# # One streaming step of two modulated layers, a hybrid attention and state-space layer and a gated convolution layer

A Trainium2 kernel in Tile, and a series of changes to it. Each change is traced through the code, then its result is given.

The kernel keeps 256 prompt and 64 sample tokens side by side as 320 columns and streams weights through `block`, which loads a block, splits it into high and low F32R halves on the scalar and vector engines, and queues three matmuls per entry in `jobs`. Layer 0 begins before its modulation is complete: `PIECES` runs the first 24 units over slices of the contraction while `ada_pe` and the generator `ada_side` produce the `mod[0]` blocks that `modulate` needs for the next slice. The generators in `tasks` (attention, time steps, state-space groups) and the side generator are advanced by `tick` between groups of matmuls. Buffers come from tagged pools, among them 21 slots of tag `G`, 18 of tag `S`, three each of `w`, `wh`, `wl` and `mm`, and a single `ada` slot. The semaphores are generated from the recorded reads and writes, and tiles of one tag get their slots in the order of their first writes in the code.

## The inputs

The reference program's inputs, by name, type and shape:

~~~text
x_prompt: float32 [1, 256, 2048]
x_sample: float32 [1, 64, 2048]
c_prompt: float32 [1, 2048]
c_sample: float32 [1, 2048]
cache_k: float32 [1, 1, 128, 8, 64]
cache_v: float32 [1, 1, 128, 8, 64]
state_conv_a: float32 [1, 1, 3, 3072]
state_ssm: float32 [1, 1, 32, 64, 128]
state_conv_c: float32 [1, 1, 2, 4096]
w_ada: float32 [2, 2048, 6144]
b_ada: float32 [2, 6144]
norm_pre: float32 [2, 2048]
norm_post: float32 [2, 2048]
w_in_even: float32 [1, 2048, 10272]
conv_a_w: float32 [1, 4, 3072]
conv_a_b: float32 [1, 3072]
dt_bias: float32 [1, 32]
a_log: float32 [1, 32]
d_skip: float32 [1, 32]
norm_ssm: float32 [1, 2048]
sinks: float32 [1, 32]
w_out_even: float32 [1, 4096, 2048]
w_in_odd: float32 [1, 2048, 16384]
conv_c_w: float32 [1, 3, 4096]
w_out_odd: float32 [1, 4096, 2048]
~~~

## The kernel

This version passes the check below. Parts that the changes do not touch are left out, as marked.

~~~python
from contextlib import ExitStack
import concourse.bass as bass
import concourse.tile as tile
from concourse import mybir
from concourse.masks import make_identity
from concourse._compat import with_exitstack
F32 = mybir.dt.float32
F32R = mybir.dt.float32r
I32 = mybir.dt.int32
AF = mybir.ActivationFunctionType
ALU = mybir.AluOpType
AX = mybir.AxisListType
PSUM = bass.MemoryType.PSUM
D = 2048
KT = D // 128
TP, TS = 256, 64
T = TP + TS
NH = 32
NEG = -1.0e30
EPS = 1e-6
LOOK = 2
SPE = 18
AHEAD = 3
RATE_A, RATE_B, RATE_C, RATE_D = 0.55, 0.2, 0.6, 0.14
SEGS = ((0, 0, TP), (1, TP, T))
@with_exitstack
def hybrid_stream_step(ctx: ExitStack, tc: tile.TileContext, i, o):
    nc = tc.nc
    V, S, G, PE = nc.vector, nc.scalar, nc.gpsimd, nc.tensor
    const = ctx.enter_context(tc.tile_pool(name="const", bufs=1))
    wp = ctx.enter_context(tc.tile_pool(name="wp", bufs=3))
    act = ctx.enter_context(tc.tile_pool(name="act", bufs=21))
    psm = ctx.enter_context(tc.tile_pool(name="psm", bufs=3, space=PSUM))
    pss = ctx.enter_context(tc.tile_pool(name="pss", bufs=4, space=PSUM))
    psa = ctx.enter_context(tc.tile_pool(name="psa", bufs=1, space=PSUM))
    dram = ctx.enter_context(tc.tile_pool(name="dram", bufs=1, space=bass.MemoryType.DRAM))
    wk = ctx.enter_context(tc.tile_pool(name="wk", bufs=2))
    ev = ExitStack()
    sp = [ev.enter_context(tc.tile_pool(name="spe", bufs=SPE)), 512]
    def gtile(name, dt=F32):
        return act.tile([128, 4, T], dt, tag="G", name=name)
    def stile(shape, name):
        t = sp[0].tile([128, sp[1]], F32, tag="S", name=name)
        n = 1
        for d in shape[1:]:
            n *= d
        t = t[:, 0:n]
        if len(shape) == 3:
            t = t.rearrange("p (a b) -> p a b", a=shape[1])
        return t[0 : shape[0]]
    def mmps(name):
        return psm.tile([128, T], F32, tag="mm", name=name)
    def sps(shape, name):
        return pss.tile(shape, F32, tag="sm", name=name)
    def load(name, ap, pool=None, eng=None):
        t = (pool or const).tile(list(ap.shape), F32, name=name)
        (eng or nc.sync).dma_start(t, ap)
        return t
# ... lines 59 to 62 left out
    w0 = [act.tile([128, 4, 256], F32, tag="G", name=f"w0_{n}") for n in range(8)]
    for n in range(4):
        nc.sync.dma_start(w0[n], i["wada0"][n])
    early = [wp.tile([128, 16, 128], F32, tag="w", name=f"early{n}") for n in range(2)]
# ... lines 67 to 74 left out
    ident = const.tile([128, 128], F32, name="ident")
    make_identity(nc, ident)
    ones = const.tile([128, 128], F32, name="ones")
    V.memset(ones, 1.0)
    tri = const.tile([128, 128], F32, name="tri")
    G.affine_select(tri, ones, pattern=[[1, 128]], base=0, channel_multiplier=-1, compare_op=ALU.is_ge, fill=0.0)
    cs = const.tile([128, KT, 32], F32, name="cs")
    V.memset(cs, 0.0)
    S.activation(cs[:, :, 0:2], cT, AF.Silu)
    es = const.tile([128, 2, 32], F32, name="es")
    V.memset(es, 0.0)
    for s in range(2):
        V.memset(es[:, s, s : s + 1], 1.0)
    jobs, tasks, wait = [], [], [0]
    side = {"gen": None, "rate": 0.0, "due": 0.0}
    def tick():
        if side["gen"]:
            side["due"] += side["rate"]
            while side["due"] >= 1.0:
                side["due"] -= 1.0
                if next(side["gen"], None) is None:
                    side["gen"] = None
                    break
        if tasks:
            wait[0] -= 1
            if wait[0] <= 0:
                step()
    def step():
        w = next(tasks[0], None)
        if w is None:
            tasks.pop(0)
            w = 1
        wait[0] = w
    def run():
        for _ in jobs.pop(0)():
            tick()
    def flush():
        while jobs:
            run()
    def finish_tasks():
        while tasks:
            step()
    def finish_side():
        while side["gen"] and next(side["gen"], None) is not None:
            pass
        side["gen"] = None
    def split(dst_h, dst_l, src):
        S.activation(dst_h, src, AF.Copy)
        V.tensor_tensor(dst_l, src, dst_h.bitcast(F32), op=ALU.subtract)
    def block(src, name, entries, h):
        if early:
            w = early.pop(0)
        else:
            w = wp.tile([128, 16, 128], F32, tag="w", name=name)
            nc.sync.dma_start(w[:, 0 : len(entries), :], src)
        for hf in range(len(entries) // 8):
            wh = wp.tile([128, 8, 128], F32R, tag="wh", name=f"{name}h{hf}")
            wl = wp.tile([128, 8, 128], F32R, tag="wl", name=f"{name}l{hf}")
            split(wh, wl, w[:, 8 * hf : 8 * hf + 8, :])
            def mm(wh=wh, wl=wl, part=entries[8 * hf : 8 * hf + 8]):
                for n, (get, kt, st, en, then) in enumerate(part):
                    ps = get()
                    xh, xl = h[0][kt // 4][:, kt % 4, :], h[1][kt // 4][:, kt % 4, :]
                    PE.matmul(ps, lhsT=wh[:, n, :], rhs=xh, start=st, stop=False)
                    PE.matmul(ps, lhsT=wh[:, n, :], rhs=xl, start=False, stop=False)
                    PE.matmul(ps, lhsT=wl[:, n, :], rhs=xh, start=False, stop=en)
                    if then:
                        then(ps)
                    if n % 4 == 3:
                        yield
            jobs.append(mm)
            while len(jobs) > LOOK:
                run()
    def once(name, make=mmps):
        got = []
        def get():
            if not got:
                got.append(make(name))
            return got[0]
        return get
    def unit(src, name, h, then):
        get = once("p" + name)
        block(src, "w" + name, [(get, k, k == 0, k == 15, then if k == 15 else None) for k in range(16)], h)
    def pair(src, name, h, k0, then):
        en = []
        for n in range(2):
            get = once(f"p{name}{n}")
            en += [(get, k0 + k, k == 0, k == 7, then[n] if k == 7 else None) for k in range(8)]
        block(src, "w" + name, en, h)
    mod = [const.tile([128, 3, KT, 2], F32, name=f"mod{l}") for l in range(2)]
    ada_ps = {}
    def ada_pe(l, b, sub, make=None, end=True, raw=None):
        if sub == 0:
            ada_ps[b] = make(f"adap{b}")[:, 0:128] if make else psa.tile([128, 128], F32, tag="ada", name=f"adap{l}_{b}")
        ps = ada_ps[b]
        w = raw
        if raw is None:
            w = wp.tile([128, 4, 512], F32, tag="w", name=f"adaw{l}_{b}_{sub}")
            nc.sync.dma_start(w, i["wada"][l, b, sub])
        for k in range(4):
            kt = 4 * sub + k
            for q in range(4):
                PE.matmul(ps[32 * q : 32 * q + 32, :], lhsT=cs[:, kt, :],
                          rhs=(w[k] if raw else w[:, k, :])[:, 128 * q : 128 * q + 128],
                          start=kt == 0, stop=kt == 15)
        if sub == 3 and end:
            ada_end(l, b, ps)
    def ada_side(blocks):
        kts = [(l, b, kt) for l, b in blocks for kt in range(16)]
        raw = {}
        def fetch(n):
            if n < len(kts):
                l, b, kt = kts[n]
                raw[n] = stile([128, 512], f"adas{l}_{b}_{kt}")
                nc.sync.dma_start(raw[n], i["wada"][l, b, kt // 4, :, kt % 4, :])
        for n in range(AHEAD):
            fetch(n)
        yield 1
        acc = None
        for n, (l, b, kt) in enumerate(kts):
            fetch(n + AHEAD)
            w = raw.pop(n)
            if kt == 0:
                acc = [stile([128, 512], f"adac{l}_{b}_{s}") for s in range(2)]
            for s in range(2):
                c = cs[:, kt, s : s + 1]
                if kt == 0:
                    V.tensor_scalar(acc[s], w, c, None, op0=ALU.mult)
                else:
                    V.scalar_tensor_tensor(acc[s], w, c, acc[s], op0=ALU.mult, op1=ALU.add)
            if kt == 15:
                ps = psa.tile([128, 128], F32, tag="ada", name=f"adap{l}_{b}")
                for s in range(2):
                    for q in range(4):
                        PE.matmul(ps[32 * q : 32 * q + 32, :], lhsT=es[:, s, :],
                                  rhs=acc[s][:, 128 * q : 128 * q + 128], start=s == 0, stop=s == 1)
                ada_end(l, b, ps)
            yield 1
    def ada_end(l, b, ps, one=None):
        row = wk.tile([128, 128], F32, tag="arow", name=f"adar{l}_{b}_{one}")
# ... lines 215 to 238 left out
    TB = ((0, 0, 128), (128, 0, 128), (192, 64, 64))
    def rstd(ps, n, name, table=False):
        v = wk.tile([128, 3], F32, tag="rv", name=name + "v")
        vh = wk.tile([128, 3], F32, tag="rh", name=name + "h")
        y = wk.tile([128, 3], F32, tag="ry", name=name + "y")
        t = wk.tile([128, 3], F32, tag="rt", name=name + "t")
        V.tensor_scalar(v, ps, 1.0 / n, EPS, op0=ALU.mult, op1=ALU.add)
        V.tensor_scalar(vh, ps, -0.5 / n, -0.5 * EPS, op0=ALU.mult, op1=ALU.add)
        if table:
            S.activation(t, v, AF.Sqrt)
            V.reciprocal(y, t)
        else:
            V.tensor_scalar(t.bitcast(I32), v.bitcast(I32), 1, None, op0=ALU.logical_shift_right)
            V.tensor_scalar(y.bitcast(I32), t.bitcast(I32), -1.0, float(0x5F3759DF), op0=ALU.mult, op1=ALU.add)
        for _ in range(1 if table else 3):
            V.tensor_tensor(t, y, y, op=ALU.mult)
            V.tensor_tensor(t, t, vh, op=ALU.mult)
            V.scalar_tensor_tensor(y, t, 1.5, y, op0=ALU.add, op1=ALU.mult)
        dg = wk.tile([128, 3, 128], F32, tag="dg", name=name + "d", bufs=1)
        pb = sps([128, T], name + "b")
        for b, (t0, c0, n_) in enumerate(TB):
            V.tensor_scalar(dg[:, b, :], ident, y[:, b : b + 1], None, op0=ALU.mult)
            PE.matmul(pb[:, t0 + c0 : t0 + c0 + n_], lhsT=ones, rhs=dg[:, b, c0 : c0 + n_], start=True, stop=True)
        return pb
    def by_token(acc, name, one):
        ps = sps([128, 3], name)
        for b, (t0, _, _) in enumerate(TB):
            PE.matmul(ps[:, b : b + 1], lhsT=acc[:, t0 : t0 + 128], rhs=one, start=True, stop=True)
        return ps
    def sumsq(acc, t, first, name):
        sq = stile([128, T], name)
        S.activation(sq, t, AF.Square)
        if first:
            V.tensor_copy(acc, sq)
        else:
            V.tensor_tensor(acc, acc, sq, op=ALU.add)
    def modulate(xt, rs, l, k0, nk, h):
        for kt in range(k0, k0 + nk):
            g, k = kt // 4, kt % 4
            if k == 0:
                h[0].append(gtile(f"hh{l}_{g}", F32R))
                h[1].append(gtile(f"hl{l}_{g}", F32R))
            t = stile([128, T], f"mt{l}_{kt}")
            for s, a, b in SEGS:
                sc, sh = mod[l][:, 1, kt, s : s + 1], mod[l][:, 0, kt, s : s + 1]
                hi = h[0][g][:, k, a:b]
                V.scalar_tensor_tensor(t[:, a:b], xt[g][:, k, a:b], sc, rs[:, a:b], op0=ALU.mult, op1=ALU.mult)
                S.activation(hi, t[:, a:b], AF.Identity, bias=sh)
                V.scalar_tensor_tensor(h[1][g][:, k, a:b], t[:, a:b], sh, hi.bitcast(F32),
                                       op0=ALU.add, op1=ALU.subtract)
    first = [(0, b, sub) for b in range(8) for sub in range(4)]
    sums = [stile([128, T], f"ss{n}") for n in range(2)]
    for k in range(KT):
        sumsq(sums[k % 2], xin[k // 4][:, k % 4, :], k < 2, f"ss0_{k}")
    acc0 = sums[0]
    V.tensor_tensor(acc0, acc0, sums[1], op=ALU.add)
    rsb = stile([128, T], "rsb")
    S.activation(rsb, rstd(by_token(acc0, "ss0t", ones[:, 0:1]), D, "r0"), AF.Copy)
    del first[0:4]
    del first[-4:]
    def ada_first(t):
        ps = psa.tile([128, 128], F32, tag="ada", name=f"adaf{t}")
        for kt in range(16):
            for q in range(2):
                PE.matmul(ps[32 * q : 32 * q + 32, :], lhsT=cs[:, kt, :],
                          rhs=w0[4 * t + kt // 4][:, kt % 4, 128 * q : 128 * q + 128], start=kt == 0, stop=kt == 15)
        ada_end(0, 0, ps, t)
    ada_first(0)
    ep = ev.enter_context(tc.tile_pool(name="ep", bufs=1))
    kT = [stile([128, 448], f"kT{p}") for p in range(4)]
    vt = [stile([128 if n < 3 else 64, 512], f"vt{n}") for n in range(4)]
    for p in range(4):
        G.dma_start(kT[p][:, 256:384], i["cachekT"][:, p, :])
# ... lines 312 to 315 left out
    dskip = load("dskip", i["dskipT"], ep, G)
    nssm = load("nssm", i["normssm"], ep, G)
    dtb = load("dtb", i["dtb"], ep, G)
    cprev = load("cprev", i["cprev"], ep, G)
    alog = ep.tile([128, NH], F32, name="alog")
    G.dma_start(alog, i["alog"].to_broadcast([128, NH]))
    nca = ep.tile([128, 24, 2, 3], F32, name="nca")
    h0 = ([], [])
    acc = [gtile(f"acc{g}") for g in range(2)]
    qps = {p: act.tile([128, 5, 4, 64], F32, tag="G", name=f"q{p}") for p in range(2)}
    gps = {p: gtile(f"g{p}") for p in range(2)}
    PIECES = ((0, 1), (1, 1), (2, 2), (4, 4), (8, 4), (12, 4))
    def start_unit(n, ps, j):
        g, u = n // 4, n % 4
        if g < 2:
            a = dst = acc[g][:, u, :]
        elif g % 2 == 0:
            a = dst = qps[g // 2 - 1][:, :, u, :]
            ps = ps.rearrange("p (c t) -> p c t", c=5)
        else:
            a = dst = gps[g // 2 - 1][:, u, :]
        if j == 0:
            S.activation(a, ps, AF.Copy)
            return
        end = j == len(PIECES) - 1
        if end and g == 0:
            for s0, s1, d0 in ((0, 256, 0), (256, 320, 384)):
                V.tensor_tensor(kT[u][:, d0 : d0 + s1 - s0], ps[:, s0:s1], a[:, s0:s1], op=ALU.add)
            G.dma_start(o["nk"][:, u, 0, :], kT[u][:, 128:256])
            G.dma_start(o["nk"][:, u, 1, :], kT[u][:, 320:448])
            return
        if end and g == 1:
            dst = stile([128, T], f"vT{u}")
        V.tensor_tensor(dst, ps, a, op=ALU.add)
        if end and g == 1:
            for m, t0, nt in ((0, 0, 128), (1, 128, 128), (3, 256, 64)):
                pt = sps([128, 128], f"vp{u}_{m}")
                PE.transpose(pt[0:nt, :], dst[:, t0 : t0 + nt], ident)
                S.activation(vt[m][:, 128 * u : 128 * u + 128], pt[0:nt, :], AF.Copy)
    modulate(xin, rsb, 0, 0, 1, h0)
    for j, (k0, nk) in enumerate(PIECES):
        nxt = PIECES[j + 1] if j + 1 < len(PIECES) else None
        left = [2 * nxt[1] if nxt and j else 0]
        aside = j == len(PIECES) - 2
        if aside:
            left[0] -= 4
        if j == 1:
            side["gen"], side["rate"] = ada_side([(0, b) for b in range(7, 8)]), 0.24
        total = left[0]
        def then(n, ps, j=j, left=left, total=total, nxt=nxt):
            start_unit(n, ps, j)
            if j == 0 and n == 8:
                ada_first(1)
                modulate(xin, rsb, 0, 1, 1, h0)
            while left[0] and (total - left[0]) < total * (n + 1) / 19:
                ada_pe(*first.pop(0))
                left[0] -= 1
                if not left[0] and not aside:
                    modulate(xin, rsb, 0, *nxt, h0)
            if aside and n == 17:
                finish_side()
                modulate(xin, rsb, 0, *nxt, h0)
        src = i["ws1"][k0] if nk == 1 else i["ws2"] if nk == 2 else i["ws4"][k0 // 4 - 1]
        nu = 8 if nk == 1 else 16 // nk
        for g in range(24 // nu):
            en = []
            for u in range(nu):
                n = nu * g + u
                get = once(f"s{j}_{n}")
                en += [(get, k0 + k, k == 0, k == nk - 1,
                        (lambda ps, n=n, f=then: f(n, ps)) if k == nk - 1 else None) for k in range(nk)]
            block(src[g], f"ws{j}{g}", en, h0)
    side["gen"] = ada_side([(0, b) for b in range(8, 12)] + [(1, b) for b in range(5)])
    later = [(1, b, sub) for b in range(5, 8) for sub in range(4)]
    side["rate"] = RATE_A
    CH = (
        (0, 0, 64, 0, ((0, 64),)),
        (64, 0, 128, 0, ((0, 128),)),
        (128, 0, 192, 0, ((0, 128), (1, 64))),
        (192, 64, 192, 64, ((0, 128), (1, 128))),
        (256, 256, 192, 0, ((2, 128), (3, 64))),
    )
    yah, yal = [None] * 4, [None] * 4
    def attention(p):
        qp, gp = qps.pop(p), gps.pop(p)
        S.activation(gp, gp, AF.Silu)
        ya = gtile(f"ya{p}")
        sk = sinks[:, p, :]
        prs = {}
        def scores(c):
# ... lines 406 to 412 left out
            mx = wk.tile([128, 4], F32, tag="mx", bufs=4, name=f"mx{nm}")
# ... lines 414 to 417 left out
            pe = wk.tile([128, 4], F32, tag="es", bufs=4, name=f"es{nm}")
            V.tensor_tensor(pe, sk, mx, op=ALU.add)
            pr = [stile([128, 2, 256], f"pr{nm}{h}") for h in range(2)]
            sm = wk.tile([128, 4], F32, tag="sum", bufs=4, name=f"sum{nm}")
            for u in range(4):
                S.activation(pr[u // 2][:, u % 2, c0 : c0 + nk], ss[u // 2][:, u % 2, 0:nk], AF.Exp,
                             bias=mx[:, u : u + 1], scale=0.125, accum_out=sm[:, u : u + 1])
            S.activation(pe, pe, AF.Exp)
            if c0:
                for h in range(2):
# ... lines 428 to 430 left out
            for h in range(2):
                V.tensor_tensor(pr[h][:, :, c0 : c0 + nk], pr[h][:, :, c0 : c0 + nk],
                                sm[:, 2 * h : 2 * h + 2].unsqueeze(2).to_broadcast([128, 2, nk]), op=ALU.mult)
            prs[c] = pr
        def turn(c):
            pr = prs.pop(c)
            pts = []
            for n, (_, kk) in enumerate(CH[c][4]):
                pp = sps([128, 4, 128], f"pt{p}_{c}{n}")
                for u in range(4):
                    PE.transpose(pp[0:kk, u, :], pr[u // 2][:, u % 2, 128 * n : 128 * n + kk], ident)
                pt = stile([128, 4, 128], f"pts{p}_{c}{n}")
                (S.activation(pt[0:kk], pp[0:kk], AF.Copy) if n == 0 else V.tensor_copy(pt[0:kk], pp[0:kk]))
                pts.append(pt)
            prs[c] = pts
        def values(c):
            pts, q0, vb = prs.pop(c), CH[c][0], CH[c][4]
            po = sps([128, 4, 64], f"o{p}_{c}")
            for n, (b, kk) in enumerate(vb):
                for h in range(2):
                    d0 = 128 * p + 64 * h
                    PE.matmul(po[64 * h : 64 * h + 64], lhsT=vt[b][0:kk, d0 : d0 + 64],
                              rhs=pts[n][0:kk, 2 * h : 2 * h + 2, :], start=n == 0, stop=n == len(vb) - 1)
            V.tensor_tensor(ya[:, :, q0 : q0 + 64], po, gp[:, :, q0 : q0 + 64], op=ALU.mult)
        for n in range(7):
            if n < 5:
                scores(n)
            yield 1
            if n >= 2:
                values(n - 2)
            yield 1
            if 1 <= n < 6:
                turn(n - 1)
            yield 1
        yah[p], yal[p] = gtile(f"yah{p}", F32R), gtile(f"yal{p}", F32R)
        split(yah[p], yal[p], ya)
    wie = i["wie"]
    flush()
    G.dma_start(o["nv"][0], vt[1])
    G.dma_start(o["nv"][1, 0:64], vt[2][64:128, :])
    G.dma_start(o["nv"][1, 64:128], vt[3])
    tasks += [attention(0), attention(1)]
    for p in range(2, 4):
        qps[p] = act.tile([128, 5, 4, 64], F32, tag="G", name=f"q{p}")
        gps[p] = gtile(f"g{p}")
        for r in range(8):
            def then(ps, p=p, r=r):
                if r < 4:
                    S.activation(qps[p][:, :, r, :], ps.rearrange("p (c t) -> p c t", c=5), AF.Copy)
                else:
                    S.activation(gps[p][:, r - 4, :], ps, AF.Copy)
                if r == 7:
                    tasks.append(attention(p))
            unit(wie[8 * p - 16 + r], f"q{p}{r}", h0, then)
    BL = ((0, 128), (128, 128), (256, 64))
    acs_b = dram.tile([3, NH, 128], F32, name="acs_b")
    acs_t = dram.tile([NH, T], F32, name="acs_t")
    dt = ep.tile([128, 3, NH], F32, name="dt")
    acum = ep.tile([128, 3, NH], F32, name="acum")
    te = ep.tile([128, 3, NH], F32, name="te")
    dec = ep.tile([128, 3, NH], F32, name="dec")
    def steps(ps):
        dtr = stile([32, T], "dtr")
        V.tensor_scalar(dtr, ps[0:32, :], dtb[:, 0:1], None, op0=ALU.add)
        tasks.append(time_steps(dtr))
    def time_steps(dtr):
        yield 1
        pd = sps([128, 3, NH], "dtp")
        V.memset(dt, 0.0)
        for b, (t0, nt) in enumerate(BL):
            PE.transpose(pd[0:nt, b, :], dtr[:, t0 : t0 + nt], ident[0:32, 0:32])
            V.tensor_copy(dt[0:nt, b, :], pd[0:nt, b, :])
        yield 1
        e_ = stile([128, 3, NH], "spe")
        s_ = stile([128, 3, NH], "sps")
        q_ = stile([128, 3, NH], "spq")
        S.activation(e_, dt, AF.Abs)
        S.activation(e_, e_, AF.Exp, scale=-1.0)
        V.tensor_scalar(s_, e_, 2.0, None, op0=ALU.add)
        V.reciprocal(s_, s_)
        V.tensor_tensor(s_, s_, e_, op=ALU.mult)
        V.tensor_tensor(q_, s_, s_, op=ALU.mult)
        V.tensor_scalar(e_, q_, 2.0 / 17, 2.0 / 15, op0=ALU.mult, op1=ALU.add)
        for n in (13, 11, 9, 7, 5, 3, 1):
            V.tensor_tensor(e_, e_, q_, op=ALU.mult)
            V.tensor_scalar(e_, e_, 2.0 / n, None, op0=ALU.add)
        V.tensor_tensor(e_, e_, s_, op=ALU.mult)
        V.scalar_tensor_tensor(dt, dt, 0.0, e_, op0=ALU.max, op1=ALU.add)
        ealog = stile([128, NH], "ealog")
        S.activation(ealog, alog, AF.Exp)
        dta = stile([128, 3, NH], "dta")
        V.scalar_tensor_tensor(dta, dt, -1.0, ealog.unsqueeze(1).to_broadcast([128, 3, NH]),
                               op0=ALU.mult, op1=ALU.mult)
        V.memset(dta[64:128, 2, :], 0.0)
        yield 5
        acp = sps([128, 2, 3, NH], "acp")
        PE.matmul(acp[:, 0], lhsT=tri, rhs=dta, start=True, stop=True)
        PE.matmul(acp[:, 1], lhsT=ones, rhs=dta, start=True, stop=True)
        V.tensor_copy(acum, acp[:, 0])
        V.tensor_tensor(te, acp[:, 1], acum, op=ALU.subtract)
        S.activation(te, te, AF.Exp)
        S.activation(dec, acp[:, 1], AF.Exp)
        V.tensor_scalar(acum, acum, -1.0, None, op0=ALU.mult)
        atp = sps([32, T], "atp")
        for b, (t0, nt) in enumerate(BL):
            PE.matmul(atp[:, t0 : t0 + nt], lhsT=dta[0:nt, b, :], rhs=tri[0:nt, 0:nt], start=True, stop=True)
        at = stile([32, T], "acumT")
        V.tensor_copy(at, atp)
        G.dma_start(acs_t, at)
        for b, (t0, nt) in enumerate(BL):
            G.dma_start(acs_b[b, :, 0:nt], at[:, t0 : t0 + nt])
    unit(wie[16], "dt", h0, steps)
    bTs, cTs, xss, zs = {}, {}, {}, {}
    def conv(ci, dst):
        def then(ps):
            xp = stile([128, 326], f"xp{ci}")
            G.memset(xp[:, 0:3], 0.0)
            G.tensor_copy(xp[:, 259:262], cprev[:, ci, :])
            S.activation(xp[:, 3:259], ps[:, 0:256], AF.Copy)
            S.activation(xp[:, 262:326], ps[:, 256:320], AF.Copy)
            G.tensor_copy(nca[:, ci, 0, :], xp[:, 256:259])
            G.tensor_copy(nca[:, ci, 1, :], xp[:, 323:326])
            cv = stile([128, 323], f"cv{ci}")
            S.activation(cv, xp[:, 0:323], AF.Identity, scale=cw[:, ci, 0:1], bias=cb[:, ci : ci + 1])
            for n in range(1, 3):
                V.scalar_tensor_tensor(cv, xp[:, n : n + 323], cw[:, ci, n : n + 1], cv, op0=ALU.mult, op1=ALU.add)
            for d0, c0, n in ((0, 0, 256), (256, 259, 64)):
                V.scalar_tensor_tensor(dst[:, d0 : d0 + n], xp[:, c0 + 3 : c0 + 3 + n], cw[:, ci, 3:4],
                                       cv[:, c0 : c0 + n], op0=ALU.mult, op1=ALU.add)
        return then
    ysh, ysl = [None] * 4, [None] * 4
    def ssd(g):
        bT, cT_, xs, z = bTs.pop(g), cTs.pop(g), xss.pop(g), zs.pop(g)
        hs = slice(8 * g, 8 * g + 8)
        sgs, xds, xws, bts, hst = {}, {}, {}, {}, [None]
        y = gtile(f"y{g}")
        def fetch(b):
            t0, nt = BL[b]
            sgs[b] = [stile([128, 4, 128], f"sg{g}_{b}{n}")[0:nt, :, 0:nt] for n in range(2)]
            for n in range(2):
                sg = sgs[b][n]
                h0_ = 8 * g + 4 * n
                G.dma_start(sg, acs_b[b : b + 1, h0_ : h0_ + 4, 0:nt].to_broadcast([nt, 4, nt]))
                G.affine_select(sg, sg, pattern=[[0, 4], [1, nt]], base=0, channel_multiplier=-1,
                                compare_op=ALU.is_ge, fill=NEG)
        def decay(b):
            nt = BL[b][1]
            for n in range(2):
                for h in range(4):
                    hd = 8 * g + 4 * n + h
                    S.activation(sgs[b][n][:, h, :], sgs[b][n][:, h, :], AF.Exp, bias=acum[0:nt, b, hd : hd + 1])
        def inputs(b):
            t0, nt = BL[b]
# ... lines 584 to 588 left out
            xds[b] = stile([128, 8, 64], "xd" + nm)[0:nt]
            V.tensor_tensor(xds[b], px[0:nt], dt[0:nt, b, hs].unsqueeze(2).to_broadcast(bc), op=ALU.mult)
            xws[b] = stile([128, 8, 64], "xw" + nm)[0:nt]
            V.tensor_tensor(xws[b], xds[b], te[0:nt, b, hs].unsqueeze(2).to_broadcast(bc), op=ALU.mult)
            pb = sps([128, 128], "pb" + nm)
            PE.transpose(pb[0:nt], bT[:, t0 : t0 + nt], ident)
            bts[b] = wk.tile([128, 128], F32, tag="bt", name="bt" + nm)
            S.activation(bts[b][0:nt], pb[0:nt], AF.Copy)
        def mix(b):
            t0, nt = BL[b]
            pcb = sps([128, 128], f"cb{g}_{b}")
            PE.matmul(pcb[0:nt, 0:nt], lhsT=bT[:, t0 : t0 + nt], rhs=cT_[:, t0 : t0 + nt], start=True, stop=True)
            for sg in sgs[b]:
                V.tensor_tensor(sg, sg, pcb[0:nt, 0:nt].unsqueeze(1).to_broadcast([nt, 4, nt]), op=ALU.mult)
# ... lines 603 to 625 left out
        def states(b):
            nt = BL[b][1]
            pst = sps([128, 8, 64], f"st{g}_{b}")
            PE.matmul(pst, lhsT=bts.pop(b)[0:nt, :], rhs=xws.pop(b), start=True, stop=True)
            hn = stile([128, 8, 64], f"h{g}_{b}")
            if b:
                V.tensor_tensor(hn, hst[0], dec[:, b, hs].unsqueeze(2).to_broadcast([128, 8, 64]), op=ALU.mult)
                V.tensor_tensor(hn, hn, pst, op=ALU.add)
                G.dma_start(o["nssm"][:, b - 1, hs, :], hn)
            else:
                S.activation(hn, pst, AF.Copy)
            hst[0] = hn
# ... lines 638 to 654 left out
        for n in range(2):
            S.activation(ea[n], ea[n], AF.Exp)
        mix(0)
        yield 1
        states(0)
        yield 1
        inputs(1)
        yield 1
        decay(1)
        outputs(0)
        yield 2
        fetch(2)
        mix(1)
        yield 2
        outputs(1)
        yield 1
        states(1)
        yield 1
        inputs(2)
        yield 1
        decay(2)
        yield 1
        mix(2)
        yield 2
        outputs(2)
        yield 1
        states(2)
        yield 1
        acc = stile([128, T], f"sa{g}")
        for n in range(4):
# ... lines 685 to 687 left out
            sumsq(acc, y[:, n, :], n == 0, f"sa{g}{n}")
            yield 1
        yield 4
        rs = rstd(by_token(acc, f"sat{g}", ones[:, 0:1]), 512, f"rg{g}")
        yield 2
        ysh[g], ysl[g] = gtile(f"ysh{g}", F32R), gtile(f"ysl{g}", F32R)
        for n in range(4):
            V.scalar_tensor_tensor(y[:, n, :], y[:, n, :], nssm[:, 4 * g + n : 4 * g + n + 1], rs,
                                   op0=ALU.mult, op1=ALU.mult)
            split(ysh[g][:, n, :], ysl[g][:, n, :], y[:, n, :])
            if n == 1:
                yield 1
    woe = i["woe"]
    ot = [None] * 4
    def group_z(g):
        zs[g] = gtile(f"z{g}")
        for n in range(4):
            unit(wie[17 + 10 * g + n], f"z{g}{n}", h0,
                 lambda ps, g=g, n=n: S.activation(zs[g][:, n, :], ps, AF.Copy))
    def group_xbc(g):
        bTs[g], cTs[g], xss[g] = stile([128, T], f"bT{g}"), stile([128, T], f"cT{g}"), gtile(f"xs{g}")
        for n in range(6):
            f = conv(16 + g, bTs[g]) if n == 0 else conv(20 + g, cTs[g]) if n == 1 else conv(4 * g + n - 2, xss[g][:, n - 2, :])
            def then(ps, f=f, n=n):
                f(ps)
                if n == 5:
                    tasks.append(ssd(g))
            unit(wie[21 + 10 * g + n], f"x{g}{n}", h0, then)
    group_z(0)
    ya = (yah, yal)
    for n in range(KT):
        def then(ps, n=n):
            if n % 4 == 0:
                ot[n // 4] = gtile(f"o{n // 4}")
            S.activation(ot[n // 4][:, n % 4, :], ps, AF.Copy)
        if n == 0:
            jobs.append(lambda: iter(finish_tasks() or ()))
        unit(woe[n], f"oa{n}", ya, then)
    side["rate"] = RATE_B
    group_xbc(0)
    for g in range(1, 4):
        group_z(g)
        group_xbc(g)
    facc = wk.tile([128, T], F32, tag="facc", name="facc0", bufs=1)
    def close(n, l, ps):
        t = ot[n // 4][:, n % 4, :]
        V.tensor_tensor(t, ps, t, op=ALU.add)
        sumsq(facc, t, n == 0, f"fq{l}{n}")
        if n == KT - 3:
            S.activation(wk.tile([128, 1], F32, tag="rt", name=f"table{l}"), facc[:, 0:1], AF.Sqrt)
        for s, a, b in SEGS:
            S.activation(t[:, a:b], t[:, a:b], AF.Identity, scale=mod[l][:, 2, n, s : s + 1])
    def add(n, ps):
        t = ot[n // 4][:, n % 4, :]
        V.tensor_tensor(t, ps, t, op=ALU.add)
    ys = (ysh, ysl)
    for m in range(8):
        pair(i["wos"][0, m], f"os{m}", ys, 0, [lambda ps, n=2 * m + u: add(n, ps) for u in range(2)])
        if m == 0:
            side["rate"] = RATE_C
    jobs.append(lambda: iter(finish_tasks() or ()))
    xr = [gtile(f"xr{g}") for g in range(4)]
    for g in range(4):
        G.dma_start(xr[g], i["xT"][:, 4 * g : 4 * g + 4, :])
    for m in range(8):
        pair(i["wos"][1, m], f"ot{m}", ys, 8, [lambda ps, n=2 * m + u: close(n, 0, ps) for u in range(2)])
        if m in (0, 1, 2, 4, 6):
            ada_pe(*later.pop(0), make=mmps, end=True)
    finish_side()
    flush()
    G.dma_start(o["nca"], nca)
    ev.close()
    od = ctx.enter_context(tc.tile_pool(name="od", bufs=1))
    sp[:] = ctx.enter_context(tc.tile_pool(name="spo", bufs=11)), 512
    x1 = [od.tile([128, 4, T], F32, name=f"x1_{g}") for g in range(4)]
    ccw = load("ccw", i["convcw"], od, G)
    cprevc = load("cprevc", i["cprevc"], od, G)
    ncc = od.tile([128, 32, 2, 2], F32, name="ncc")
# ... lines 766 to 768 left out
        def start(ns):
            for n in ns:
                PE.matmul(pa[n], lhsT=ident, rhs=xs[n // 4][:, n % 4, :], start=True, stop=False)
# ... lines 772 to 817 left out
    def wc_block(j):
        en = []
        for n in range(4):
            en += [(p4[n], 4 * j + k, j == 0 and k == 0, j == 3 and k == 3,
                    (lambda ps, n=n: channels(0, n, ps)) if j == 3 and k == 3 else None) for k in range(4)]
        block(i["wc"][j], f"wc{j}", en, h1)
    pq = mmps("x1s")
    def square(n, t):
        sq = stile([128, T], f"x1q{n}")
        S.activation(sq, t, AF.Square)
        PE.matmul(pq, lhsT=ones, rhs=sq, start=n == 0, stop=n == KT - 1)
    def more(n=1):
        for _ in range(n):
            if later:
                ada_pe(*later.pop(0), make=mmps, end=False)
# ... lines 833 to 846 left out
    for c in range(32):
        if c % 4 == 0:
            def fresh(c=c):
                for m in range(2):
                    yo[m][c // 4 % 4] = gtile(f"y{m}{c}", F32R)
                return iter(())
# ... lines 853 to 860 left out
        if c == 15:
            for n in range(KT):
                def then(ps, n=n):
                    if n % 4 == 0:
                        ot[n // 4] = gtile(f"oo{n // 4}")
                    S.activation(ot[n // 4][:, n % 4, :], ps, AF.Copy)
                unit(i["woo"][n, 0], f"od{n}", yo, then)
    facc = wk.tile([128, T], F32, tag="facc", name="facc1", bufs=1)
# ... lines 869 to 873 left out
    def store(n, t):
        if n >= 12:
            nc.sync.dma_start(o["y"][:, n : n + 1, :], x1[3][:, n - 12 : n - 11, :])
        elif n % 2:
            nc.sync.dma_start(o["y"][:, n - 1 : n + 1, :], x1[n // 4][:, n % 4 - 1 : n % 4 + 1, :])
    residual(1, x1, store, [PE, G, V, G] * 3 + [PE, G, G, V])
def _layout(a):
# ... lines 881 to 883 left out
    def units(w, cols):
        k = w.shape[0] // 128
        return c(w.reshape(k, 128, w.shape[1])[:, :, cols].transpose(2, 1, 0, 3))
    def byfeat(v, *shape):
        return c(v.reshape(*shape, -1, 128).transpose(len(shape) + 1, *range(len(shape) + 1)))
    r = {}
    x = np.concatenate([a["x_prompt"][0], a["x_sample"][0]], 0)
    r["xT"] = c(x.reshape(T, KT, 128).transpose(2, 1, 0))
    cc = np.concatenate([a["c_prompt"], a["c_sample"]], 0)
    r["cT"] = c(cc.reshape(2, KT, 128).transpose(2, 1, 0))
    tiles = [[2 * b, 2 * b + 1, 16 + 2 * b, 17 + 2 * b] for b in range(8)]
    tiles += [[32 + 4 * b + n for n in range(4)] for b in range(4)]
    w = a["w_ada"].reshape(2, 4, 4, 128, 48, 128)
    r["wada"] = c(w[:, :, :, :, tiles, :].transpose(0, 4, 1, 3, 2, 5, 6)).reshape(2, 12, 4, 128, 4, 512)
    r["wada0"] = c(np.stack([w[0][:, :, :, [t, 16 + t], :] for t in range(2)]).transpose(0, 1, 3, 2, 4, 5)).reshape(
        8, 128, 4, 256)
    r["badaT"] = byfeat(a["b_ada"], 2, 3)
# ... lines 901 to 913 left out
    for g in range(4):
        cols += [z0 + 128 * (4 * g + n) + i128 for n in range(4)]
        cols += [x0 + 2048 + 128 * g + i128, x0 + 2560 + 128 * g + i128]
        cols += [x0 + 128 * (4 * g + n) + i128 for n in range(4)]
    wi = np.concatenate([a["w_in_even"][0], np.zeros((D, 1), np.float32)], 1)
    def pieces(w, nk):
        n = 16 // nk
        return w.reshape(-1, n, 128, n, nk, 128).transpose(3, 0, 2, 1, 4, 5).reshape(n, -1, 128, 16, 128)
    wu = units(wi, np.array(cols))
    r["ws1"] = c(wu[:24].reshape(3, 8, 128, 16, 128).transpose(3, 0, 2, 1, 4)[:2])
    r["ws2"] = c(pieces(wu[:24], 2)[1])
    r["ws4"] = c(pieces(wu[:24], 4)[1:])
    r["wie"] = wu[24:]
    r["sinksT"] = c(np.repeat(a["sinks"][0].reshape(4, 2, 2, 2, 1), 64, 4).transpose(3, 4, 0, 1, 2)).reshape(128, 4, 4)
    r["convaw"] = c(a["conv_a_w"][0].reshape(4, 24, 128).transpose(2, 1, 0))
    r["convab"] = c(a["conv_a_b"][0].reshape(24, 128).T)
    r["cprev"] = c(a["state_conv_a"][0, 0].reshape(3, 24, 128).transpose(2, 1, 0))
    r["dskipT"] = c(np.repeat(a["d_skip"][0], 64).reshape(16, 128).T)
    r["normssm"] = c(a["norm_ssm"][0].reshape(16, 128).T)
    r["dtb"] = c(a["dt_bias"].reshape(32, 1))
    r["alog"] = c(a["a_log"].reshape(1, 32))
    r["cachekT"] = c(a["cache_k"][0, 0].reshape(128, 4, 128).transpose(2, 1, 0))
    r["cachev"] = c(a["cache_v"][0, 0].reshape(128, 512))
    r["ssmT"] = c(a["state_ssm"][0, 0].transpose(2, 0, 1))
    wo = a["w_out_even"][0]
    rows = np.concatenate([2048 + head(p, rr) for p in range(4) for rr in range(4)])
    n16 = np.arange(D).reshape(16, 128)
    r["woe"] = units(wo[rows], n16)
    r["wos"] = c(pieces(units(wo[:2048], n16), 8))
    kinds = np.arange(16384).reshape(4, 32, 128)[[0, 2, 3, 1]].transpose(1, 0, 2).reshape(128, 128)
    wu = units(a["w_in_odd"][0], kinds)
    r["wio"] = wu[4:].reshape(31, 4, 128, 16, 128)
    r["wc"] = c(pieces(wu[0:4], 4)[:, 0])
    r["convcw"] = c(a["conv_c_w"][0].reshape(3, 32, 128).transpose(2, 1, 0))
    r["cprevc"] = c(a["state_conv_c"][0, 0].reshape(2, 32, 128).transpose(2, 1, 0))
    wo = a["w_out_odd"][0]
    r["woo"] = np.stack([units(wo[:2048], n16), units(wo[2048:], n16)], 1)
    return r
_OUTS = {
# ... lines 953 to 955 left out
    "nca": (128, 24, 2, 3),
    "nssm": (128, 2, NH, 64),
    "ncc": (128, 32, 2, 2),
}
def kernel(**inputs):
# ... lines 961 to 965 left out
    ins = {n: nc.dram_tensor(f"in_{n}", a.shape, F32, kind="ExternalInput").ap() for n, a in arrays.items()}
    outs = {n: nc.dram_tensor(f"out_{n}", s, F32, kind="ExternalOutput").ap() for n, s in _OUTS.items()}
# ... lines 968 to 971 left out
    c = np.ascontiguousarray
    y = r["y"].transpose(2, 1, 0).reshape(T, D)
    nk = r["nk"].transpose(2, 3, 1, 0).reshape(2, 1, 1, 128, 8, 64)
    nv = r["nv"].reshape(2, 1, 1, 128, 8, 64)
    nca = r["nca"].transpose(2, 3, 1, 0).reshape(2, 1, 1, 3, 3072)
    nssm = r["nssm"].transpose(1, 2, 3, 0).reshape(2, 1, 1, 32, 64, 128)
# ... lines 978 to 981 left out
~~~

## The check

Each version is built for the chip and then run in the instruction-level simulator with its race detector on. The run must end, and the outputs must be finite and agree with the reference within bounds. A version can fail by a data race (a PSUM bank conflict among them), a semaphore race, a deadlock, NaN or inf, wrong values, a read of memory that it has not written, or a refusal by the build. The simulator fills memory that was never written with NaN and refuses most reads of bytes that still belong to an earlier tile. Tile gives a tile its slot at its first write; tiles of one tag take their slots in the order in which the code first writes them, while other ready work may be reordered; a deadlock over slots is found when the kernel is built.

## Change 1, to the kernel above

~~~diff
--- before.py
+++ after.py
@@ -358,9 +358,9 @@
         left = [2 * nxt[1] if nxt and j else 0]
         aside = j == len(PIECES) - 2
         if aside:
-            left[0] -= 4
+            left[0] -= 8
         if j == 1:
-            side["gen"], side["rate"] = ada_side([(0, b) for b in range(7, 8)]), 0.24
+            side["gen"], side["rate"] = ada_side([(0, b) for b in range(6, 8)]), 0.5
         total = left[0]
         def then(n, ps, j=j, left=left, total=total, nxt=nxt):
             start_unit(n, ps, j)
~~~

This change hands block 6 of the layer-0 modulation from `ada_pe` to `ada_side`, which already makes block 7, and raises the side rate from 0.24 to 0.5. Two things are to be checked: whether the single `ada` buffer of `psa` can be granted each time `ada_side` reaches `kt == 15`, and whether `first` and `ada_side` together write every `mod[0]` block before the `modulate` that reads it.

With `LOOK = 2`, two jobs of piece 0 are pending when the generator is installed. Each job ticks twice, so rate 0.5 gives one `ada_side` step per job. The first step only fetches, so block 6 meets `kt == 15` on step 17: after 2 jobs of piece 0, 3 of piece 1, 6 of piece 2 and 6 of piece 3, at unit 11. In piece 3 `total * (n + 1) / 19`, with total 8, calls `ada_pe` for block 5 at units 9, 11, 14 and 16.

Block 6's `ps` thus asks for the only `ada` slot while block 5's `ps` holds it. Block 5's remaining matmuls can move ahead, but `ada_end` must empty it through a `row` of tag `arow`, and block 6's `row` comes first in the code. The slot waits for block 5's `row`, that for block 6's `row`, and that for block 6's `ps`, which waits for the slot.

Coverage holds as written: 20 entries make blocks 1 to 5, and `finish_side()` precedes the last `modulate`. But `kt` 10 and 11 need block 5, so piece 4 jams `mm`, `wh` and `w`.

Verdict: it deadlocks.

Result: the version deadlocked.

~~~text
DeadlockException: Deadlock detected!
Tile adap0_6_1522 (needed by I-1523, InstMatmult from kernel.py::209) is waiting for a slot of tag 'ada' of pool 'psa' (bufs=1); all of that tag's slots are held by adap0_5_1445.
Tile ws41h1_1871 (needed by I-1873, InstActivation from kernel.py::122) is waiting for a slot of tag 'wh' of pool 'wp' (bufs=3); all of that tag's slots are held by ws40h0_1761, ws40h1_1797, ws41h0_1835.
Tile s4_3_1889 (needed by I-1890, InstMatmult from kernel.py::138) is waiting for a slot of tag 'mm' of pool 'psm' (bufs=3); all of that tag's slots are held by s4_0_1839, s4_1_1853, s4_2_1875.
Tile ws44_2055 (needed by I-2056, InstDMACopy from kernel.py::129) is waiting for a slot of tag 'w' of pool 'wp' (bufs=3); all of that tag's slots are held by ws41_1833, ws42_1907, ws43_1981.
[cut]
~~~

## Change 2, to the kernel above

~~~diff
--- before.py
+++ after.py
@@ -121,11 +121,11 @@
     def split(dst_h, dst_l, src):
         S.activation(dst_h, src, AF.Copy)
         V.tensor_tensor(dst_l, src, dst_h.bitcast(F32), op=ALU.subtract)
-    def block(src, name, entries, h):
+    def block(src, name, entries, h, pool=wp):
         if early:
             w = early.pop(0)
         else:
-            w = wp.tile([128, 16, 128], F32, tag="w", name=name)
+            w = pool.tile([128, 16 if pool is wp else 8, 128], F32, tag="w" if pool is wp else "G", name=name)
             nc.sync.dma_start(w[:, 0 : len(entries), :], src)
         for hf in range(len(entries) // 8):
             wh = wp.tile([128, 8, 128], F32R, tag="wh", name=f"{name}h{hf}")
@@ -322,8 +322,8 @@
     nca = ep.tile([128, 24, 2, 3], F32, name="nca")
     h0 = ([], [])
     acc = [gtile(f"acc{g}") for g in range(2)]
-    qps = {p: act.tile([128, 5, 4, 64], F32, tag="G", name=f"q{p}") for p in range(2)}
-    gps = {p: gtile(f"g{p}") for p in range(2)}
+    qps = {p: act.tile([128, 5, 4, 64], F32, tag="G", name=f"q{p}") for p in range(3)}
+    gps = {p: gtile(f"g{p}") for p in range(3)}
     PIECES = ((0, 1), (1, 1), (2, 2), (4, 4), (8, 4), (12, 4))
     def start_unit(n, ps, j):
         g, u = n // 4, n % 4
@@ -360,7 +360,7 @@
         if aside:
             left[0] -= 4
         if j == 1:
-            side["gen"], side["rate"] = ada_side([(0, b) for b in range(7, 8)]), 0.24
+            side["gen"], side["rate"] = ada_side([(0, b) for b in range(7, 8)]), .24
         total = left[0]
         def then(n, ps, j=j, left=left, total=total, nxt=nxt):
             start_unit(n, ps, j)
@@ -384,7 +384,7 @@
                 get = once(f"s{j}_{n}")
                 en += [(get, k0 + k, k == 0, k == nk - 1,
                         (lambda ps, n=n, f=then: f(n, ps)) if k == nk - 1 else None) for k in range(nk)]
-            block(src[g], f"ws{j}{g}", en, h0)
+            block(src[g], f"ws{j}{g}", en, h0, act if j==1 else wp)
     side["gen"] = ada_side([(0, b) for b in range(8, 12)] + [(1, b) for b in range(5)])
     later = [(1, b, sub) for b in range(5, 8) for sub in range(4)]
     side["rate"] = RATE_A
~~~

This change lets `block` load the weights of piece `j == 1` into `act` tiles of tag `G`, and creates `qps` and `gps` for three heads groups instead of two. Two things are to be checked: whether the 21 `G` slots suffice in first-write order with `w0` and `xin` live, and whether the early `q2` and `g2` tiles may stay unwritten until the later loop replaces them.

In first-write order tag `G` receives four tiles for `xin`, eight `w0` tiles, two of `h0`, two `acc`, the first weight tile, `q0`, `g0`, the second weight tile and `q1`: 21 tiles. The next, `g1`, needs a slot back. `ada_first(0)`, called before the pieces, is the last reader of `w0[0]` to `w0[3]` and needs no later tile, so four slots return. `ada_first(1)` at `n == 8` returns four more. A weight tile holds 8 × 128 elements against 4 × 320 in a slot, covers the eight entries of an `nk == 1` block, and is read only by `split`. Late in the pieces at most four `xin`, eight `h0`, two `acc` and four query and gate tiles make 18.

`range(24 // nu)` stops at unit 23, so `g // 2 - 1` in `start_unit` is at most 1 and nothing writes the early `q2` or `g2`. A slot is taken at the first write, so both take none. The loop over `range(2, 4)` replaces both entries before `attention(2)` pops them.

Verdict: it passes the check.

Result: the version passed the check.

## Change 3, on top of change 2

~~~diff
--- before.py
+++ after.py
@@ -121,11 +121,11 @@
     def split(dst_h, dst_l, src):
         S.activation(dst_h, src, AF.Copy)
         V.tensor_tensor(dst_l, src, dst_h.bitcast(F32), op=ALU.subtract)
-    def block(src, name, entries, h, pool=wp):
+    def block(src, name, entries, h):
         if early:
             w = early.pop(0)
         else:
-            w = pool.tile([128, 16 if pool is wp else 8, 128], F32, tag="w" if pool is wp else "G", name=name)
+            w = wp.tile([128, 16, 128], F32, tag="w", name=name)
             nc.sync.dma_start(w[:, 0 : len(entries), :], src)
         for hf in range(len(entries) // 8):
             wh = wp.tile([128, 8, 128], F32R, tag="wh", name=f"{name}h{hf}")
@@ -367,24 +367,24 @@
             if j == 0 and n == 8:
                 ada_first(1)
                 modulate(xin, rsb, 0, 1, 1, h0)
-            while left[0] and (total - left[0]) < total * (n + 1) / 19:
+            while left[0] and (total - left[0]) < total * (n + 1) / 26:
                 ada_pe(*first.pop(0))
                 left[0] -= 1
                 if not left[0] and not aside:
                     modulate(xin, rsb, 0, *nxt, h0)
-            if aside and n == 17:
+            if aside and n == 23:
                 finish_side()
                 modulate(xin, rsb, 0, *nxt, h0)
         src = i["ws1"][k0] if nk == 1 else i["ws2"] if nk == 2 else i["ws4"][k0 // 4 - 1]
         nu = 8 if nk == 1 else 16 // nk
-        for g in range(24 // nu):
+        for g in range(32 // nu):
             en = []
             for u in range(nu):
                 n = nu * g + u
                 get = once(f"s{j}_{n}")
                 en += [(get, k0 + k, k == 0, k == nk - 1,
                         (lambda ps, n=n, f=then: f(n, ps)) if k == nk - 1 else None) for k in range(nk)]
-            block(src[g], f"ws{j}{g}", en, h0, act if j==1 else wp)
+            block(src[g], f"ws{j}{g}", en, h0)
     side["gen"] = ada_side([(0, b) for b in range(8, 12)] + [(1, b) for b in range(5)])
     later = [(1, b, sub) for b in range(5, 8) for sub in range(4)]
     side["rate"] = RATE_A
@@ -469,8 +469,8 @@
     G.dma_start(o["nv"][0], vt[1])
     G.dma_start(o["nv"][1, 0:64], vt[2][64:128, :])
     G.dma_start(o["nv"][1, 64:128], vt[3])
-    tasks += [attention(0), attention(1)]
-    for p in range(2, 4):
+    tasks += [attention(0), attention(1), attention(2)]
+    for p in range(3, 4):
         qps[p] = act.tile([128, 5, 4, 64], F32, tag="G", name=f"q{p}")
         gps[p] = gtile(f"g{p}")
         for r in range(8):
@@ -481,7 +481,7 @@
                     S.activation(gps[p][:, r - 4, :], ps, AF.Copy)
                 if r == 7:
                     tasks.append(attention(p))
-            unit(wie[8 * p - 16 + r], f"q{p}{r}", h0, then)
+            unit(wie[r], f"q{p}{r}", h0, then)
     BL = ((0, 128), (128, 128), (256, 64))
     acs_b = dram.tile([3, NH, 128], F32, name="acs_b")
     acs_t = dram.tile([NH, T], F32, name="acs_t")
@@ -539,7 +539,7 @@
         G.dma_start(acs_t, at)
         for b, (t0, nt) in enumerate(BL):
             G.dma_start(acs_b[b, :, 0:nt], at[:, t0 : t0 + nt])
-    unit(wie[16], "dt", h0, steps)
+    unit(wie[8], "dt", h0, steps)
     bTs, cTs, xss, zs = {}, {}, {}, {}
     def conv(ci, dst):
         def then(ps):
@@ -702,7 +702,7 @@
     def group_z(g):
         zs[g] = gtile(f"z{g}")
         for n in range(4):
-            unit(wie[17 + 10 * g + n], f"z{g}{n}", h0,
+            unit(wie[9 + 10 * g + n], f"z{g}{n}", h0,
                  lambda ps, g=g, n=n: S.activation(zs[g][:, n, :], ps, AF.Copy))
     def group_xbc(g):
         bTs[g], cTs[g], xss[g] = stile([128, T], f"bT{g}"), stile([128, T], f"cT{g}"), gtile(f"xs{g}")
@@ -712,7 +712,7 @@
                 f(ps)
                 if n == 5:
                     tasks.append(ssd(g))
-            unit(wie[21 + 10 * g + n], f"x{g}{n}", h0, then)
+            unit(wie[13 + 10 * g + n], f"x{g}{n}", h0, then)
     group_z(0)
     ya = (yah, yal)
     for n in range(KT):
@@ -920,10 +920,10 @@
         n = 16 // nk
         return w.reshape(-1, n, 128, n, nk, 128).transpose(3, 0, 2, 1, 4, 5).reshape(n, -1, 128, 16, 128)
     wu = units(wi, np.array(cols))
-    r["ws1"] = c(wu[:24].reshape(3, 8, 128, 16, 128).transpose(3, 0, 2, 1, 4)[:2])
-    r["ws2"] = c(pieces(wu[:24], 2)[1])
-    r["ws4"] = c(pieces(wu[:24], 4)[1:])
-    r["wie"] = wu[24:]
+    r["ws1"] = c(wu[:32].reshape(4, 8, 128, 16, 128).transpose(3, 0, 2, 1, 4)[:2])
+    r["ws2"] = c(pieces(wu[:32], 2)[1])
+    r["ws4"] = c(pieces(wu[:32], 4)[1:])
+    r["wie"] = wu[32:]
     r["sinksT"] = c(np.repeat(a["sinks"][0].reshape(4, 2, 2, 2, 1), 64, 4).transpose(3, 4, 0, 1, 2)).reshape(128, 4, 4)
     r["convaw"] = c(a["conv_a_w"][0].reshape(4, 24, 128).transpose(2, 1, 0))
     r["convab"] = c(a["conv_a_b"][0].reshape(24, 128).T)
~~~

This change returns `block` to `wp` alone, runs 32 units instead of 24 through the pieces, and shifts the pacing constants, the host arrays and the `wie` indices to match. Two things are to be checked: whether every `wie` index selects its intended columns of `wu[32:]`, and whether `psa`'s one `ada` buffer can serve `ada_side` at `kt == 15` alongside the `ada_pe` blocks.

The version it starts from reads `wu[24:]` at 0 to 15 for groups 2 and 3, 16 for `dt`, then `17 + 10 * g + n` and `21 + 10 * g + n`. Units 24 to 31 now run in the pieces, where `g // 2 - 1` is 2, and every remaining index falls by eight over `wu[32:]`. The columns are the intended ones.

For `ada`, pieces 0 to 4 have 4, 4, 8, 16 and 16 jobs. Two jobs of piece 0 are pending when `ada_side` starts, and each job ticks twice at .24. Block 7 meets `kt == 15` on step 17, at tick 71: the first tick of the sixth job of piece 4, after unit 10. With total 4 and divisor 26, block 6's `ada_pe` calls fall at units 0, 6, 13 and 19. Block 7's `ps` asks for the one slot that block 6's `ps` holds. That is emptied by `ada_end` through a `row` of tag `arow`, whose first write is ordered behind block 7's `row`, which needs block 7's `ps`. The circle is closed. Piece 5 lacks `kt` 12, and `wh` and `w` fill.

Verdict: it deadlocks.

Result: the version deadlocked.

~~~text
DeadlockException: Deadlock detected!
Tile adap0_7_2307 (needed by I-2308, InstMatmult from kernel.py::209) is waiting for a slot of tag 'ada' of pool 'psa' (bufs=1); all of that tag's slots are held by adap0_6_2100.
Tile ws51h1_2778 (needed by I-2780, InstActivation from kernel.py::122) is waiting for a slot of tag 'wh' of pool 'wp' (bufs=3); all of that tag's slots are held by ws50h0_2674, ws50h1_2706, ws51h0_2740.
Tile ws54_2988 (needed by I-2989, InstDMACopy from kernel.py::129) is waiting for a slot of tag 'w' of pool 'wp' (bufs=3); all of that tag's slots are held by ws51_2738, ws52_2816, ws53_2922.
If the tiles on a line above must be live at the same time, raise bufs= for their tag or give some of them another tag.
  line 968, in kernel: with tile.TileContext(nc) as tc:
~~~

## Change 4, on top of change 2

~~~diff
--- before.py
+++ after.py
@@ -322,8 +322,8 @@
     nca = ep.tile([128, 24, 2, 3], F32, name="nca")
     h0 = ([], [])
     acc = [gtile(f"acc{g}") for g in range(2)]
-    qps = {p: act.tile([128, 5, 4, 64], F32, tag="G", name=f"q{p}") for p in range(3)}
-    gps = {p: gtile(f"g{p}") for p in range(3)}
+    qps = {p: act.tile([128, 5, 4, 64], F32, tag="G", name=f"q{p}") for p in range(2)}
+    gps = {p: gtile(f"g{p}") for p in range(2)}
     PIECES = ((0, 1), (1, 1), (2, 2), (4, 4), (8, 4), (12, 4))
     def start_unit(n, ps, j):
         g, u = n // 4, n % 4
@@ -360,7 +360,7 @@
         if aside:
             left[0] -= 4
         if j == 1:
-            side["gen"], side["rate"] = ada_side([(0, b) for b in range(7, 8)]), .24
+            side["gen"], side["rate"] = ada_side([(0, b) for b in range(7, 8)]), 0.24
         total = left[0]
         def then(n, ps, j=j, left=left, total=total, nxt=nxt):
             start_unit(n, ps, j)
@@ -702,7 +702,7 @@
     def group_z(g):
         zs[g] = gtile(f"z{g}")
         for n in range(4):
-            unit(wie[17 + 10 * g + n], f"z{g}{n}", h0,
+            unit(wie[9 + 10 * g + n], f"z{g}{n}", h0,
                  lambda ps, g=g, n=n: S.activation(zs[g][:, n, :], ps, AF.Copy))
     def group_xbc(g):
         bTs[g], cTs[g], xss[g] = stile([128, T], f"bT{g}"), stile([128, T], f"cT{g}"), gtile(f"xs{g}")
@@ -712,7 +712,7 @@
                 f(ps)
                 if n == 5:
                     tasks.append(ssd(g))
-            unit(wie[21 + 10 * g + n], f"x{g}{n}", h0, then)
+            unit(wie[13 + 10 * g + n], f"x{g}{n}", h0, then)
     group_z(0)
     ya = (yah, yal)
     for n in range(KT):
@@ -920,10 +920,10 @@
         n = 16 // nk
         return w.reshape(-1, n, 128, n, nk, 128).transpose(3, 0, 2, 1, 4, 5).reshape(n, -1, 128, 16, 128)
     wu = units(wi, np.array(cols))
-    r["ws1"] = c(wu[:24].reshape(3, 8, 128, 16, 128).transpose(3, 0, 2, 1, 4)[:2])
-    r["ws2"] = c(pieces(wu[:24], 2)[1])
-    r["ws4"] = c(pieces(wu[:24], 4)[1:])
-    r["wie"] = wu[24:]
+    r["ws1"] = c(wu[:32].reshape(4, 8, 128, 16, 128).transpose(3, 0, 2, 1, 4)[:2])
+    r["ws2"] = c(pieces(wu[:32], 2)[1])
+    r["ws4"] = c(pieces(wu[:32], 4)[1:])
+    r["wie"] = wu[32:]
     r["sinksT"] = c(np.repeat(a["sinks"][0].reshape(4, 2, 2, 2, 1), 64, 4).transpose(3, 4, 0, 1, 2)).reshape(128, 4, 4)
     r["convaw"] = c(a["conv_a_w"][0].reshape(4, 24, 128).transpose(2, 1, 0))
     r["convab"] = c(a["conv_a_b"][0].reshape(24, 128).T)
~~~

This change returns `qps` and `gps` to two entries, packs 32 units into `ws1`, `ws2` and `ws4`, starts `wie` at unit 32, and lowers the indices in `group_z` and `group_xbc` by eight. Two things are to be checked: whether `wie[8 * p - 16 + r]` and `wie[16]` select their intended columns of `wu[32:]`, and whether units 24 to 31 are still computed somewhere.

The version it starts from has `wie` begin at unit 24, so `8 * p - 16 + r` means units 24 to 31 and 32 to 39, `wie[16]` unit 40, and `17 + 10 * g + n` starts the z units at 41. With `wu[32:]`, the lowered `9 + 10 * g + n` and `13 + 10 * g + n` still start at units 41 and 45. The other two uses keep their old numbers. For `p = 2` the loop now reads units 32 to 39, which belong to group 3. For `p = 3` it reads units 40 to 47: the `dt` unit, four z units and three convolution inputs of group 0. `wie[16]` is unit 48, which `group_xbc(0)` also reads as `13 + 3`.

Units 24 to 31 are packed into `ws1`, `ws2` and `ws4`, but `for g in range(24 // nu)` stops at unit 23 and `wie` starts at 32. Nothing multiplies by them.

So `attention(2)` and `attention(3)` use the wrong queries and gates. `dtr` holds convolution-input rows plus `dtb`, which corrupts `dt`, `te` and `dec` and with them `o["nssm"]` and the hidden state.

Verdict: it gives wrong values.

Result: the version gave wrong values.

~~~text
output 0 (1, 256, 2048): relative error 4.031e-01 (under 2e-2 is asked for); farthest at (0, 163, 443): -1.2629621028900146 for 4.444244861602783
output 1 (1, 64, 2048): relative error 3.595e-01 (under 2e-2 is asked for); farthest at (0, 46, 277): 1.9322597980499268 for -3.5402684211730957
output 2 (1, 1, 128, 8, 64): relative error 1.001e-06 (under 2e-2 is asked for); farthest at (0, 0, 89, 1, 62): -2.1174068450927734 for -2.117396593093872
output 3 (1, 1, 128, 8, 64): relative error 1.006e-06 (under 2e-2 is asked for); farthest at (0, 0, 55, 6, 14): 2.2091310024261475 for 2.209120988845825
output 4 (1, 1, 3, 3072): relative error 1.016e-06 (under 2e-2 is asked for); farthest at (0, 0, 2, 495): 4.040132522583008 for 4.040124416351318
[cut]
~~~

## Change 5, to the kernel above

~~~diff
--- before.py
+++ after.py
@@ -295,7 +295,6 @@
     rsb = stile([128, T], "rsb")
     S.activation(rsb, rstd(by_token(acc0, "ss0t", ones[:, 0:1]), D, "r0"), AF.Copy)
     del first[0:4]
-    del first[-4:]
     def ada_first(t):
         ps = psa.tile([128, 128], F32, tag="ada", name=f"adaf{t}")
         for kt in range(16):
@@ -322,8 +321,8 @@
     nca = ep.tile([128, 24, 2, 3], F32, name="nca")
     h0 = ([], [])
     acc = [gtile(f"acc{g}") for g in range(2)]
-    qps = {p: act.tile([128, 5, 4, 64], F32, tag="G", name=f"q{p}") for p in range(2)}
-    gps = {p: gtile(f"g{p}") for p in range(2)}
+    qps = {p: act.tile([128, 5, 4, 64], F32, tag="G", name=f"q{p}") for p in range(3)}
+    gps = {p: gtile(f"g{p}") for p in range(3)}
     PIECES = ((0, 1), (1, 1), (2, 2), (4, 4), (8, 4), (12, 4))
     def start_unit(n, ps, j):
         g, u = n // 4, n % 4
@@ -356,28 +355,20 @@
     for j, (k0, nk) in enumerate(PIECES):
         nxt = PIECES[j + 1] if j + 1 < len(PIECES) else None
         left = [2 * nxt[1] if nxt and j else 0]
-        aside = j == len(PIECES) - 2
-        if aside:
-            left[0] -= 4
-        if j == 1:
-            side["gen"], side["rate"] = ada_side([(0, b) for b in range(7, 8)]), 0.24
         total = left[0]
         def then(n, ps, j=j, left=left, total=total, nxt=nxt):
             start_unit(n, ps, j)
             if j == 0 and n == 8:
                 ada_first(1)
                 modulate(xin, rsb, 0, 1, 1, h0)
-            while left[0] and (total - left[0]) < total * (n + 1) / 19:
+            while left[0] and (total - left[0]) < total * (n + 1) / 26:
                 ada_pe(*first.pop(0))
                 left[0] -= 1
-                if not left[0] and not aside:
+                if not left[0]:
                     modulate(xin, rsb, 0, *nxt, h0)
-            if aside and n == 17:
-                finish_side()
-                modulate(xin, rsb, 0, *nxt, h0)
         src = i["ws1"][k0] if nk == 1 else i["ws2"] if nk == 2 else i["ws4"][k0 // 4 - 1]
         nu = 8 if nk == 1 else 16 // nk
-        for g in range(24 // nu):
+        for g in range(32 // nu):
             en = []
             for u in range(nu):
                 n = nu * g + u
@@ -469,8 +460,8 @@
     G.dma_start(o["nv"][0], vt[1])
     G.dma_start(o["nv"][1, 0:64], vt[2][64:128, :])
     G.dma_start(o["nv"][1, 64:128], vt[3])
-    tasks += [attention(0), attention(1)]
-    for p in range(2, 4):
+    tasks += [attention(0), attention(1), attention(2)]
+    for p in range(3, 4):
         qps[p] = act.tile([128, 5, 4, 64], F32, tag="G", name=f"q{p}")
         gps[p] = gtile(f"g{p}")
         for r in range(8):
@@ -481,7 +472,7 @@
                     S.activation(gps[p][:, r - 4, :], ps, AF.Copy)
                 if r == 7:
                     tasks.append(attention(p))
-            unit(wie[8 * p - 16 + r], f"q{p}{r}", h0, then)
+            unit(wie[r], f"q{p}{r}", h0, then)
     BL = ((0, 128), (128, 128), (256, 64))
     acs_b = dram.tile([3, NH, 128], F32, name="acs_b")
     acs_t = dram.tile([NH, T], F32, name="acs_t")
@@ -539,7 +530,7 @@
         G.dma_start(acs_t, at)
         for b, (t0, nt) in enumerate(BL):
             G.dma_start(acs_b[b, :, 0:nt], at[:, t0 : t0 + nt])
-    unit(wie[16], "dt", h0, steps)
+    unit(wie[8], "dt", h0, steps)
     bTs, cTs, xss, zs = {}, {}, {}, {}
     def conv(ci, dst):
         def then(ps):
@@ -702,7 +693,7 @@
     def group_z(g):
         zs[g] = gtile(f"z{g}")
         for n in range(4):
-            unit(wie[17 + 10 * g + n], f"z{g}{n}", h0,
+            unit(wie[9 + 10 * g + n], f"z{g}{n}", h0,
                  lambda ps, g=g, n=n: S.activation(zs[g][:, n, :], ps, AF.Copy))
     def group_xbc(g):
         bTs[g], cTs[g], xss[g] = stile([128, T], f"bT{g}"), stile([128, T], f"cT{g}"), gtile(f"xs{g}")
@@ -712,7 +703,7 @@
                 f(ps)
                 if n == 5:
                     tasks.append(ssd(g))
-            unit(wie[21 + 10 * g + n], f"x{g}{n}", h0, then)
+            unit(wie[13 + 10 * g + n], f"x{g}{n}", h0, then)
     group_z(0)
     ya = (yah, yal)
     for n in range(KT):
@@ -920,10 +911,10 @@
         n = 16 // nk
         return w.reshape(-1, n, 128, n, nk, 128).transpose(3, 0, 2, 1, 4, 5).reshape(n, -1, 128, 16, 128)
     wu = units(wi, np.array(cols))
-    r["ws1"] = c(wu[:24].reshape(3, 8, 128, 16, 128).transpose(3, 0, 2, 1, 4)[:2])
-    r["ws2"] = c(pieces(wu[:24], 2)[1])
-    r["ws4"] = c(pieces(wu[:24], 4)[1:])
-    r["wie"] = wu[24:]
+    r["ws1"] = c(wu[:32].reshape(4, 8, 128, 16, 128).transpose(3, 0, 2, 1, 4)[:2])
+    r["ws2"] = c(pieces(wu[:32], 2)[1])
+    r["ws4"] = c(pieces(wu[:32], 4)[1:])
+    r["wie"] = wu[32:]
     r["sinksT"] = c(np.repeat(a["sinks"][0].reshape(4, 2, 2, 2, 1), 64, 4).transpose(3, 4, 0, 1, 2)).reshape(128, 4, 4)
     r["convaw"] = c(a["conv_a_w"][0].reshape(4, 24, 128).transpose(2, 1, 0))
     r["convab"] = c(a["conv_a_b"][0].reshape(24, 128).T)
~~~

This change drops the early `ada_side` pass so that `ada_pe` does all of `first`, and moves the third query and gate group into the pieces, with 32 units and shifted `wie` indices. Two things are to be checked: whether the 28 entries of `first` complete each `mod[0]` block before its `modulate`, and whether the 21 `G` slots hold three `qps` and `gps` pairs without deadlock.

`first` starts with 32 entries and loses four, leaving blocks 1 to 7, 28 entries. `left` is 4, 8, 8 and 8 for pieces 1 to 4, which is 28. Block `b` carries `kt` values `2 * b` and `2 * b + 1`, so the four groups are exactly what `modulate` needs for slices (2, 2), (4, 4), (8, 4) and (12, 4). With divisor 26 the last entry falls at unit 19 for total 4 and unit 22 for total 8, inside 32 units, and `modulate` follows at once. No side generator exists until the loop ends, so the `ada` slot serves one block at a time, in order. Blocks 8 to 11 take `ada_side` 65 steps, reached in `group_xbc(0)`, before `close` reads them.

In `G`, eight `w0`, four `xin`, two of `h0`, two `acc` and six query and gate tiles would make 22, but `ada_first(0)` has already finished with four `w0` tiles. Late in the pieces at most four `xin`, eight `h0`, two `acc` and those six make 20. Later, eight `h0`, the eight query and gate tiles of four groups, `z0`, `ya0`, `yah0` and `yal0` again make 20. Each finished `attention` returns as many query and gate tiles as it keeps outputs. Under the `woe` units eight `h0`, the eight outputs, `z0` and four `ot` tiles make 21. No circle forms.

Verdict: it passes the check.

Result: the version passed the check.
